# A change to a kernel

A Trainium2 kernel in Tile. Each change is traced through the code before it is run; then its result is given, and at the end why.

## The inputs

From the reference program:

~~~python
D_MODEL = 1024
BATCH = 1
SEQ = 1024
DEPTH = 2
DEC_BATCH = 8
DEC_SEQ = 8
PAST_LEN = 8192
PAGE_SIZE = 128
N_PAIRS = DEPTH // 2
A_WIDTH = D_MODEL // 2
CONV_WIDTH = 3
B_WIDTH = D_MODEL // 2
HEAD_SIZE = 64
B_HEADS = B_WIDTH // HEAD_SIZE
DECAY_LORA = 64
AAA_LORA = 64
C_WIDTH = D_MODEL // 2
POOL_WINDOWS = (2, 4, 8, 16)
POOL_GROUPS = len(POOL_WINDOWS)
POOL_GROUP_DIM = C_WIDTH // POOL_GROUPS
POOL_HIST = max(POOL_WINDOWS) - 1
D_WIDTH = D_MODEL // 2
CHUNK = 128
D_GROUPS = 4
D_GROUP_DIM = D_WIDTH // D_GROUPS
SHIFT_COLS = 3 * B_WIDTH + DECAY_LORA + AAA_LORA
EVEN_COLS = 4 * A_WIDTH + SHIFT_COLS + B_WIDTH
ODD_COLS = 2 * C_WIDTH + 3 * D_WIDTH
RMS_EPS = 1e-6
LN_EPS = 1e-5
GN_EPS = 64e-5
kernel_name = "hybrid_conv_rwkv7_pool_chunkmlp_step"
_drawn_inputs = setup_inputs
def setup_inputs(seed: int = 0) -> dict:
    key = jax.random.key(seed)
    ks = jax.random.split(key, 32)
    nrm = lambda i, shape, s=1.0: s * jax.random.normal(ks[i], shape, jnp.float32)
    return {
        "x_prompt": nrm(0, (BATCH, SEQ, D_MODEL)),
        "x_sample": nrm(1, (DEC_BATCH, DEC_SEQ, D_MODEL)),
        "state_conv": nrm(2, (N_PAIRS, DEC_BATCH, CONV_WIDTH - 1, A_WIDTH)),
        "state_shift": nrm(3, (N_PAIRS, DEC_BATCH, SHIFT_COLS)),
        "state_wkv": nrm(4, (N_PAIRS, DEC_BATCH, B_HEADS, HEAD_SIZE, HEAD_SIZE), 0.3),
        "state_pool": nrm(5, (N_PAIRS, DEC_BATCH, POOL_HIST, C_WIDTH)),
        "norm_w": 1.0 + nrm(6, (DEPTH, D_MODEL), 0.1),
        "final_norm_w": 1.0 + nrm(7, (D_MODEL,), 0.1),
        "w_in_even": nrm(8, (N_PAIRS, D_MODEL, EVEN_COLS), D_MODEL ** -0.5),
        "conv_w": nrm(9, (N_PAIRS, CONV_WIDTH, A_WIDTH), CONV_WIDTH ** -0.5),
        "shift_mu": jax.random.uniform(ks[10], (N_PAIRS, SHIFT_COLS), jnp.float32),
        "w0": 0.5 + nrm(11, (N_PAIRS, B_WIDTH), 0.5),
        "w2": nrm(12, (N_PAIRS, DECAY_LORA, B_WIDTH), 0.5 * DECAY_LORA ** -0.5),
        "a0": nrm(13, (N_PAIRS, B_WIDTH), 0.1),
        "a2": nrm(14, (N_PAIRS, AAA_LORA, B_WIDTH), 0.5 * AAA_LORA ** -0.5),
        "k_k": 0.85 + nrm(15, (N_PAIRS, B_WIDTH), 0.1),
        "k_a": 1.0 + nrm(16, (N_PAIRS, B_WIDTH), 0.1),
        "r_k": nrm(17, (N_PAIRS, B_HEADS, HEAD_SIZE), 0.1),
        "gn_g": 1.0 + nrm(18, (N_PAIRS, B_WIDTH), 0.1),
        "gn_b": nrm(19, (N_PAIRS, B_WIDTH), 0.01),
        "w_out_even": nrm(20, (N_PAIRS, A_WIDTH + B_WIDTH, D_MODEL), (A_WIDTH + B_WIDTH) ** -0.5),
        "w_in_odd": nrm(21, (N_PAIRS, D_MODEL, ODD_COLS), D_MODEL ** -0.5),
        "pool_w": nrm(22, (N_PAIRS, POOL_GROUPS, POOL_GROUP_DIM, POOL_GROUP_DIM), POOL_GROUP_DIM ** -0.5),
        "pool_scale": 1.0 + nrm(23, (N_PAIRS, C_WIDTH), 0.1),
        "v_ln_g": 1.0 + nrm(24, (N_PAIRS, D_WIDTH), 0.1),
        "v_ln_b": nrm(25, (N_PAIRS, D_WIDTH), 0.01),
        "spatial_w": nrm(26, (N_PAIRS, D_GROUPS, CHUNK, CHUNK), CHUNK ** -0.5),
        "spatial_b": 1.0 + nrm(27, (N_PAIRS, D_GROUPS, CHUNK), 0.1),
        "w_out_odd": nrm(28, (N_PAIRS, C_WIDTH + D_WIDTH, D_MODEL), (C_WIDTH + D_WIDTH) ** -0.5),
    }
def setup_inputs(seed=0):
    import zlib
    import numpy as np
    out = dict(_drawn_inputs(seed))
    spreads = {}
    factors = {'gn_b': 8.0, 'v_ln_b': 5.621}
    for name, (base, spread) in spreads.items():
        noise = np.random.default_rng([zlib.crc32(name.encode()), seed]).standard_normal(out[name].shape)
        drawn = base * np.exp(spread * noise) if base else spread * noise
        out[name] = __import__('jax').numpy.asarray(drawn.astype(out[name].dtype))
    for name, factor in factors.items():
        out[name] = (out[name] * factor).astype(out[name].dtype)
    return out
~~~

## The kernel

This version passes the check below. Parts that the changes do not touch are left out, as marked.

~~~python
import numpy as np
import concourse.bass as bass
import concourse.tile as tile
from concourse import mybir
F32 = mybir.dt.float32
F32R = mybir.dt.float32r
AF = mybir.ActivationFunctionType
ALU = mybir.AluOpType
AX = mybir.AxisListType
PSUM = bass.MemoryType.PSUM
DRAM = bass.MemoryType.DRAM
KT = 8
RB = 10
# ... lines 14 to 19 stand in the diff
PV = {}
_o = 0
for _n, _w in (("norm0", 8), ("norm1", 8), ("normf", 8), ("mu", 13), ("k_k", 4), ("k_a", 4), ("r_k", 4),
               ("a0", 4), ("gn_g", 4), ("gn_b", 4), ("cw0", 4), ("cw1", 4), ("cw2", 4),
               ("pscale", 4), ("ln_g", 4), ("ln_b", 4), ("w0", 4)):
# ... lines 25 to 29 left out
for _n, _w in (("ident", 128), ("mG", 128), ("mGm", 128), ("mGs", 128), ("half", 1), ("halfm", 1), ("bd", 2),
               ("bd128", 128), ("bmask", 8), ("tri128", 128), ("icnt", 64)):
# ... lines 32 to 34 left out
def constants():
# ... lines 36 to 40 left out
    put("ident", np.eye(128))
    j = np.arange(64)
    si, ti = (i % 64)[:, None], j[None]
    half = np.where(i < 64, -0.5, 1.0)[:, None]
    g = np.concatenate([half * (si < ti), half * (si <= ti)], 1)
    put("mG", g)
    put("mGm", np.roll(g, 64, 0))
    put("mGs", g * np.tile(si // 8 == ti // 8, (1, 2)))
# ... lines 49 to 51 left out
    put("bd128", (i[:, None] // 64 == i[None] // 64))
# ... lines 53 to 60 left out
def build(nc, tc, a):
# ... lines 62 to 64 left out
    def pool(name, bufs=1, space=None, es=ctx, **kw):
        if space is not None:
            kw["space"] = space
        return es.enter_context(tc.tile_pool(name=name, bufs=bufs, **kw))
    def mk(p, shape, name, bufs=1, dt=F32):
        return p.tile(list(shape), dt, name=name, tag=name, bufs=bufs)
    V, A, G, PE = nc.vector, nc.scalar, nc.gpsimd, nc.tensor
    mm, tt, stt = PE.matmul, V.tensor_tensor, V.scalar_tensor_tensor
# ... lines 73 to 79 left out
    def C(name, rows=128):
        o, w = CS[name]
        return cst[:rows, o:o + w]
    def P(name, j):
        o, w = PV[name]
        return pv[:, o + j:o + j + 1]
    ident = C("ident")
    nhalf = mk(cpool, [128, 8], "nhalf")
    G.memset(nhalf, 0.5)
    nc.scalar.dma_start(pv, a["pv"])
    A.mul(nhalf, nhalf, -1.0)
    a0h = mk(cpool, [128, 4], "a0h")
    V.tensor_scalar(a0h, pv[:, PV["a0"][0]:PV["a0"][0] + 4], 0.5, None, ALU.mult)
    w0h = mk(cpool, [128, 4], "w0h")
    V.tensor_scalar(w0h, pv[:, PV["w0"][0]:PV["w0"][0] + 4], 0.5, None, ALU.mult)
    kah = mk(cpool, [128, 4], "kah")
    V.tensor_scalar(kah, pv[:, PV["k_a"][0]:PV["k_a"][0] + 4], 0.5, None, ALU.mult)
    kah1 = mk(cpool, [128, 4], "kah1")
    V.tensor_scalar(kah1, pv[:, PV["k_a"][0]:PV["k_a"][0] + 4], -0.5, 1.0, ALU.mult, ALU.add)
    kkbd = mk(cpool, [128, 4, 2], "kkbd")
# ... lines 100 to 103 left out
    G.memset(go_on, 1.0)
    G.memset(go_on[:, ::64], 0.0)
    onesc = mk(cpool, [128, 2], "onesc")
    G.memset(onesc, 1.0)
    urgent = tc.high_priority
# ... lines 109 to 111 left out
    def weight(src):
        out = []
        for q in range(2):
            raw = mk(wpool, [128, 4, 128], "wraw", 4)
            with tc.issue_after(first["x"].pop(0) if len(first["x"]) > 1 else first["x"][0]):
                nc.sync.dma_start(raw, src[:, 4 * q:4 * q + 4, :])
            hi = mk(wpool, [128, 4, 128], "whi", WB, F32R)
            lo = mk(wpool, [128, 4, 128], "wlo", WB, F32R)
            with tc.high_priority():
                A.copy(hi, raw)
                tt(lo, raw, hi.bitcast(F32), ALU.subtract)
# ... lines 123 to 135 stand in the diff
            step(x)
    def finish():
        while streams:
            step(min(streams, key=lambda x: x[0]))
    def product(ps, w, h, c0, n):
        for k in range(KT):
            wh, wl = w[k // 4]
            hh, hl = h[k]
            mm(ps, wh[:, k % 4, :], hh[:, c0:c0 + n], start=k == 0, stop=False)
            mm(ps, wh[:, k % 4, :], hl[:, c0:c0 + n], start=False, stop=False)
            mm(ps, wl[:, k % 4, :], hh[:, c0:c0 + n], start=False, stop=k == KT - 1)
            if k in (3, 7):
                half_done()
    def split_to(hi, lo, x):
        A.copy(hi, x)
        tt(lo, x, hi.bitcast(F32), ALU.subtract)
    def token_rstd(acc, n, ms, psp, pname, pb=2):
        ng = (n + 127) // 128
        ss = mk(psp, [128, 512], pname, pb)
        for g in range(ng):
            t = min(128, n - 128 * g)
            mm(ss[:t, g:g + 1], acc[:, 128 * g:128 * g + t], onesc[:, 0:1], start=True, stop=True)
        for g, k, t in ((0, n // 128, 128), (n // 128, 1, n % 128)):
            if t:
                V.tensor_scalar(ms[:t, g:g + k], ss[:t, g:g + k], 1.0 / 1024, RMS_EPS, ALU.mult, ALU.add)
                G.tensor_tensor(ms[:t, g:g + k], ms[:t, g:g + k], nhalf[:t, 0:k], ALU.pow)
    def spread_rstd(ms, n, sp, psp, pname, dname="d", rstd=None, pb=2):
        ng = (n + 127) // 128
        rx = mk(sp, [128, 384], dname, 1).rearrange("p (g t) -> p g t", g=3)
        rt = mk(psp, [128, 512], pname, pb)
        for g, k, t in ((0, n // 128, 128), (n // 128, 1, n % 128)):
            if t:
                V.tensor_copy(rx[:t, g:g + k, :], ms[:t, g:g + k].unsqueeze(2).broadcast_to([t, k, 128]))
        for g in range(ng):
            t = min(128, n - 128 * g)
            PE.transpose(rt[:, 128 * g:128 * g + t], rx[:t, g, :], ident[:t, :t])
        if rstd is None:
            rstd = mk(sp, [128, 384], "rms_r", 1)
# ... lines 174 to 179 left out
    rw = pool("rw", es=l0)
    pc = pool("pc", 4, space=PSUM, es=l0)
    spare = [1, 0, 0]
    def psum_d(n):
        t = mk(pc, [128, 512], "pp", 4) if spare and spare.pop() else mk(pd, [128, 512], "dn", 2)
        return t[:, :n]
# ... lines 186 to 189 left out
    V.tensor_scalar(kkn_, pv[:, PV["k_k"][0]:PV["k_k"][0] + 4], -1.0, None, ALU.mult)
# ... lines 191 to 194 left out
    G.memset(pcarry, 0.0)
    def raw_h(B):
        n, c0 = B.n, B.c0
        acc, h, xs = mk(cpool, [128, 384], "acc"), [], []
        for q in range(3):
            t = mk(rw, [128, 8, 128], "GT", 6).rearrange("p a b -> p (a b)")
            for k in range(3 * q, min(3 * q + 3, KT)):
# ... lines 202 to 205 left out
                A.mul(hi[:, :n], x, P("norm0", k))
                stt(lo[:, :n], x, P("norm0", k), hi.bitcast(F32)[:, :n], ALU.mult, ALU.subtract)
                h.append((hi, lo))
                xs.append(x)
                if k == 1:
                    first["x"] = [getattr(ld, "ins", ld)]
        first["x"].append(getattr(ld, "ins", ld))
        with tc.issue_after(getattr(ld, "ins", ld)):
            nc.sync.dma_start(cst, a["cst"])
        for k, x in enumerate(xs):
            if k == 0:
                sqi = act(acc[:, :n], x, AF.Square)
            else:
                sq = tmp()
                sqi = act(sq[:, :n], x, AF.Square)
                tt(acc[:, :n], acc[:, :n], sq[:, :n], ALU.add)
        with tc.issue_after(getattr(sqi, "ins", sqi)):
            nc.scalar.dma_start(wa2, a["wa2"])
            nc.scalar.dma_start(shst, a["shift"])
            nc.scalar.dma_start(cvst, a["conv"])
# ... lines 226 to 237 stand in the diff
        acc = mk(cpool, [128, 384], "acc")
        for k in range(KT):
            x = mk(ev, [128, 384], "x", 6)
            nc.sync.dma_start(x[:, :n], a["xT"][k, :, c0:c0 + n])
            if k == 0:
                act(acc[:, :n], x[:, :n], AF.Square)
            else:
                sq = mk(ev, [128, 384], "d", 1)
                act(sq[:, :n], x[:, :n], AF.Square)
                tt(acc[:, :n], acc[:, :n], sq[:, :n], ALU.add)
        B.acc = acc
    def rms_token(B):
        B.ms0 = mk(ev, [128, 4], "rms_m", 2)
        token_rstd(B.acc, B.n, B.ms0, pd, "dn")
    def rms_spread(B):
        B.rstd = spread_rstd(B.ms0, B.n, ev, pd, "dn")
    def rms_h(B):
        n, c0 = B.n, B.c0
        h = []
        for k in range(KT):
            x = mk(ev, [128, 384], "x", 6)
            nc.sync.dma_start(x[:, :n], a["xT"][k, :, c0:c0 + n])
            with urgent():
                stt(x[:, :n], x[:, :n], P("norm0", k), B.rstd[:, :n], ALU.mult, ALU.mult)
            hi = mk(ring, [128, 384], "hi", RB, F32R)
            lo = mk(ring, [128, 384], "lo", RB, F32R)
            with urgent():
                split_to(hi[:, :n], lo[:, :n], x[:, :n])
            h.append((hi, lo))
# ... lines 267 to 277 stand in the diff
        else:
            A.copy(q[:, 1:1 + n], ps)
        if B.i == 0:
            G.memset(q[:, 0:1], 0.0)
        else:
            G.tensor_copy(q[:, 0:1], carry[:, j:j + 1])
        d = mk(ev, [128, 384], "d", 1)
        tt(d[:, :n], q[:, 0:n], q[:, 1:1 + n], ALU.subtract)
        if B.i == 0:
            tt(d[:, 0:65:8], shst[:, j, :], q[:, 1:66:8], ALU.subtract)
            G.tensor_copy(shout[:, j, 0:8], q[:, 8:65:8])
        if B.i < 2:
            G.tensor_copy(carry[:, j:j + 1], q[:, n:n + 1])
# ... lines 291 to 315 stand in the diff
        for p in range(4):
            w = weight(a["win0"][29 + p])
            ps = psum_d(n)
            product(ps, w, h, 0, n)
            z = mk(ev, [128, 384], "yst", 2)
            if B.i == 0:
                tt(z[:, :n], ps, B.rstd, ALU.mult)
            act(z[:, :n], z[:, :n] if B.i == 0 else ps, AF.Silu)
            nc.sync.dma_start(B.sz[:, p, :n], z[:, :n])
    def mixer_a(B, h, js):
# ... lines 326 to 329 left out
        def part(t):
            w = weight(a["win0"][t])
            ps = psum_d(n)
            product(ps, w, h, 0, n)
            return ps
        for j in js:
            ps = part(8 + j)
            ac = mk(ev, [128, 384], "ma", 3)
            with urgent():
                if smp:
                    tt(ac[:, :n], ps, B.rstd2, ALU.mult)
                else:
                    A.copy(ac[:, :n], ps)
# ... lines 343 to 345 left out
            with urgent():
                G.tensor_copy(up[:, 0:2], pcarry[:, j, :])
                tt(up[:, 2:2 + npr], ps[:, s0:], ac[:, s0:n], ALU.mult)
                if smp:
                    us = mk(ev, [128, 8, 10], "us", 1)
                    G.tensor_copy(us[:, :, 0:2], cvst[:, j])
# ... lines 352 to 385 left out
    def tmp(name="tm", bufs=3):
        return mk(rw, [128, 512], name, bufs)
    def pp():
        return mk(pc, [128, 512], "pp", 4)
    def big4(name="iv"):
        return mk(rw, [128, 32, 32], name, 2)
    def v3(x, n=4):
        return x.rearrange("p (a b) -> p a b", a=n)
    def of_half(x, e, how="(p e) s t -> e s p t"):
        return x.rearrange(how, e=2)[e]
    def rwkv_begin(B):
# ... lines 397 to 399 left out
        B.ng = (n - s0) // 128
        B.gl = ([(0, 64, None)] if smp else []) + [(s0 + 128 * g, 128, g) for g in range(B.ng)]
        B.i0 = 1 if smp else 0
        B.nch = 2 * B.ng + B.i0
        B.PC = mk(rw, [128, 6, 4], "PC", 2)
        B.GT, B.BK, B.AR, B.XT = {}, {}, {}, {}
        B.bon = mk(dr, [128, 4, 384], f"bn{B.i}")
        B.vd = mk(dr, [384, 512], f"vd{B.i}")
        B.yr = mk(dr, [128, 4, 384], f"yr{B.i}")
        B.dl = mk(dr, [B.nch, 8, 64, 64], f"dl{B.i}")
    def rwkv_prep(B, t0, T, g):
        cols = slice(t0, t0 + T)
        nc_ = 8 if g is None else 2
        ng_ = 1 if g is None else 2
        Lc = T // nc_
        BK = B.BK[g] = mk(units, [128, 4, 2, 2, 64], "BK", 3)
        AR = B.AR[g] = mk(units, [128, 4, 2, 2, 64], "AR", 3)
        sb, sk, sa, sr = (X[:, :, 0:ng_, q, :] for X in (BK, AR) for q in (0, 1))
        def c4(x):
            return x.rearrange("p a (c s) -> p a c s", c=nc_)
        if g is None:
            m4 = lambda x: x[:, :, 0, :].rearrange("p a (c s) -> p a c s", c=8)
# ... lines 422 to 432 stand in the diff
            act(ta[:, s], ap[:, s], AF.Tanh, bias=a0h[:, p:p + 1], scale=0.5)
# ... lines 434 to 454 stand in the diff
        c4p = lt[:, :4 * T].rearrange("p (a c s) -> p a c s", a=4, c=nc_)
# ... lines 456 to 464 stand in the diff
        kkn = tmp("kkn", 1)[:, :4 * T]
# ... lines 466 to 472 stand in the diff
            act(kp[:, s], ta[:, s], AF.Identity, scale=kah[:, p:p + 1], bias=kah1[:, p:p + 1])
        tt(v3(kp), v3(kp), B.KS[:, :, cols], ALU.mult)
        stt(ta, ta, 1.0, kkn, ALU.add, ALU.mult)
        def scaled(x, q):
            x = x.rearrange("p (a c s) -> p a c s", a=4, c=nc_)
            if g is None:
                tt(m4((sb, sk)[q]), x, iP, ALU.mult)
            else:
# ... lines 481 to 495 stand in the diff
            for p in range(4):
                for e in range(2):
                    r = slice(64 * e, 64 * e + 64)
                    mm(gp[e][:, p * 128:(p + 1) * 128], BK[r, p, c, :, :].rearrange("p a s -> p (a s)"),
                       AR[r, p, c, :, :].rearrange("p a s -> p (a s)"), start=True, stop=True)
            for e in range(2):
                tt(GT[:, e::2, :], v3(gp[e]), m[e].unsqueeze(1).broadcast_to([128, 4, 128]), ALU.mult)
            B.GT[ci] = GT
            i = 0 if g is None else B.i0 + ci
            if g is None:
                nc.gpsimd.dma_start(B.dl[i].rearrange("h s t -> s h t"), GT[0:64, :, 0:64])
# ... lines 507 to 533 stand in the diff
        Q = 2 * n8
        Lb = big4()
        for (t0, T, g) in B.gl:
            lo, k = (0, 1) if g is None else (i0 + 2 * g, 2)
# ... lines 538 to 541 left out
        X = big4()
        G.memset(X[:Q], 0.0)
        G.memset(X[:Q].rearrange("p a b -> p (a b)")[:, 0:1024:33], 1.0)
        prod = mk(rw, [128, 256], "prod")
        for q in range(31):
            k, r = q + 1, 31 - q
            o = X[:Q, 0:k, k:32]
            pr = prod[:Q, 0:k * r].rearrange("p (k r) -> p k r", k=k)
            tt(pr, X[:Q, 0:k, q:q + 1].broadcast_to([Q, k, r]),
               Lb[:Q, q:q + 1, k:32].broadcast_to([Q, k, r]), ALU.mult)
            tt(o, o, pr, ALU.add)
# ... lines 553 to 556 left out
        V.tensor_copy(Xn[:n8], X[:n8].rearrange("p k i -> p i k"))
        B.dn = mk(dr, [nch, 8, 32, 32], f"dn{B.i}")
        nc.gpsimd.dma_start(B.dn.rearrange("i h k t -> (i h) k t"), Xn[:n8])
    def rwkv_merge(B, g):
# ... lines 561 to 567 stand in the diff
        i = 2 * g + B.i0
# ... lines 569 to 575 stand in the diff
                j = 4 * c + p
                for e in range(2):
                    mm(qps[64 * e + 32:64 * e + 64, j * 32:j * 32 + 32],
                       B.GT[2 * g + c][64 * e:64 * e + 32, 2 * p + e, 32:64], X11[64 * e:64 * e + 32, j, :],
                       start=True, stop=True)
        qs = mk(rw, [128, 8, 32], "qs", 1)
# ... lines 582 to 588 stand in the diff
                r = slice(64 * e + 32, 64 * e + 64)
                mm(xps[64 * e:64 * e + 32, j * 32:j * 32 + 32], qs[r, j, :], XT[r, j, 32:64], start=True, stop=True)
        for e in range(2):
            r = slice(64 * e, 64 * e + 32)
            A.copy(XT[r, :, 32:64], v3(xps[r, 0:256], 8))
        for c in range(2):
            for e in range(2):
                r = slice(64 * e, 64 * e + 64)
                A.copy(B.GT[2 * g + c][r, e::2, 0:64], B.AR[g][r, :, c, 0, :])
    def vload(B, dst, l0_, e):
        nc.sync.dma_start(dst, B.vd[l0_:l0_ + 64, 256 * e:256 * e + 256].rearrange("s (p v) -> s p v", p=4))
# ... lines 600 to 602 left out
    def sample_parts(B):
        t = big4("i4").rearrange("p a b -> p (a b)")
        bkT, UV = v3(t[:, 0:512], 8), v3(t[:, 512:1024], 8)
        for e in range(2):
            vload(B, UV[64:128, e::2, :], 0, e)
        bps = pp()
        for p in range(4):
            PE.transpose(bps[:, p * 128:(p + 1) * 128], B.BK[None][:, p, 0, :, :].rearrange("p a s -> p (a s)"), ident)
        A.mul(bkT, v3(bps, 8), C("half"))
        return bkT, UV
    def chunk_parts(B, g, c):
# ... lines 614 to 616 left out
        bps = [pp(), pp()]
        for p in range(4):
            for e in range(2):
                r = slice(64 * e, 64 * e + 64)
                PE.transpose(bps[e][:, p * 64:(p + 1) * 64], B.BK[g][r, p, c, :, :].rearrange("p a s -> p (a s)"),
                             ident[r, r])
        for e in range(2):
            A.mul(bkT[:, :, e, :], v3(bps[e][:, 0:256]), C("halfm" if e else "half"))
        return bkT, UV
    def group_norm(yp, T):
# ... lines 627 to 630 left out
        yc = tmp("yc", 2)
        yc3 = v3(yc[:T], 8)
        tt(yc3, y3, sm[:T].unsqueeze(2).broadcast_to([T, 8, 64]), ALU.subtract)
        sq = tmp("iP", 1)
# ... lines 635 to 641 left out
    def group_out(B, yc, t0, T):
        bz = tmp()[:, :4 * T]
        nc.sync.dma_start(v3(bz), B.bon[:, :, t0:t0 + T])
        z = tmp()[:, :4 * T]
        nc.sync.dma_start(v3(z), B.sz[:, :, t0:t0 + T])
        ft = pp()
        if T == 64:
            for p in range(4):
                PE.transpose(ft[:, p * T:(p + 1) * T], yc[:T, p * 128:(p + 1) * 128], ident[:T, :T])
        else:
            for c in range(2):
                for p in range(4):
                    for e in range(2):
                        r, q = slice(64 * e, 64 * e + 64), p * T + 64 * c
                        j = (4 * c + p) * 64
                        mm(ft[r, q:q + 64], yc[r, j:j + 64], ident[r, r], start=True, stop=True)
        y = tmp("iP", 1)[:, :4 * T]
        for p in range(4):
            s = slice(p * T, (p + 1) * T)
            act(y[:, s], ft[:, s], AF.Identity, scale=P("gn_g", p), bias=P("gn_b", p))
        tt(y, y, bz, ALU.add)
        tt(y, y, z, ALU.mult)
        nc.sync.dma_start(B.yr[:, :, t0:t0 + T], v3(y))
    def rwkv_chunk(B, g, c, parts, yps):
        l0_ = B.gl[g + B.i0][0] + 64 * c
        XT, AR, GT = B.XT[g], B.AR[g], B.GT[2 * g + c]
# ... lines 668 to 671 left out
        if SV is None:
            SV = mk(rw, [128, 4, 2, 64], "SV", 2)
            for e in range(2):
                G.memset(SV[half[e], :, e, :], 0.0)
        if (g, c) == (0, 0):
            vload2(B, SV, l0_)
        def cols(p, q=0):
            return slice(q + 64 * p, q + 64 * p + 64)
        rps = mk(pc, [128, 512], "pch", 1)
        for p, e in heads:
            mm(rps[half[e], cols(p)], GT[:, 2 * p + e, 0:64], SV[:, p, e, :], start=True, stop=True)
        RH = mk(rw, [128, 4, 64], "RH", 1)
        A.copy(RH, v3(rps[:, 0:256]))
# ... lines 685 to 704 stand in the diff
            s3 = v3(sps[half[e], 0:256])
            tt(s3, s3, SV[half[e], :, e, :], ALU.add)
            tt(SVn[half[e], :, e, :], s3, B.PC[half[e], 2 * g + c, :].unsqueeze(2).broadcast_to([64, 4, 64]), ALU.mult)
        if not last:
# ... lines 709 to 713 left out
    def rwkv_sample(B):
        GT, AR = B.GT[4], B.AR[None]
        def s0(p):
            t = tmp()
            nc.sync.dma_start(t, a["wkv"][2 * p:2 * p + 2].rearrange("e k b v -> (e k) (b v)"))
            return v3(t, 8)
        ab = mk(rw, [128, 8, 128], "GT", 6).rearrange("k (p e) (q t) -> k p e q t", e=2, q=2)
        G.memset(ab, 0.0)
        for e in range(2):
            A.copy(ab[64 * e:64 * e + 64, :, e], AR[64 * e:64 * e + 64, :, 0])
# ... lines 724 to 737 stand in the diff
                for e in range(2):
                    x = ra[u][v, :, :, e, :, t]
                    A.copy(r1[0:64, 4 * u + e:4 * u + 4:2].rearrange("v p (b t) -> v p b t", b=4)[:, :, :, t],
# ... lines 741 to 792 stand in the diff
        h = []
        for k in range(KT):
            x = mk(ev, [128, 384], *(("x", 6) if B.i == 0 else ("ma", 3)))
# ... lines 796 to 799 left out
            h.append((hi, lo))
        acc = None
        for t in range(8):
            if t in norms:
                norm1(norms[t])
            w = weight(a["wout0"][t])
            ps = psum_d(n)
            product(ps, w, h, 0, n)
# ... lines 808 to 811 left out
            with urgent():
                tt(x[:, :n], ps, x[:, :n], ALU.add)
                if t == 0:
                    acc = mk(cpool, [128, 384], "acc")
                    act(acc[:, :n], x[:, :n], AF.Square)
                else:
                    sq = mk(ev, [128, 384], "d", 1)
                    act(sq[:, :n], x[:, :n], AF.Square)
                    tt(acc[:, :n], acc[:, :n], sq[:, :n], ALU.add)
            xd = mk(dr, [128, 384], f"xd{B.i}_{t}")
            nc.sync.dma_start(xd[:, :n], x[:, :n])
            x1dr[(B.i, t)] = xd
        late.append((B, acc))
# ... lines 825 to 832 left out
    for i in range(3):
        B = Blk()
        B.i, (B.c0, B.n) = i, BLK[i]
        Bs.append(B)
# ... lines 837 to 840 left out
    def recur(B):
        merged = [0]
        B.done = 0
        def merge():
            for t0, T, g in B.gl:
# ... lines 846 to 875 stand in the diff
        return merge(), chain()
    def prep(B, before=None):
# ... lines 878 to 904 stand in the diff
    rms_token(b2)
    mixer_a(b1, hs[1], (1, 2))
# ... lines 907 to 919 stand in the diff
    nc.scalar.dma_start(a["shout"], shout)
    nc.scalar.dma_start(a["cvout"], cvout)
# ... lines 922 to 928 left out
    def norm1(B):
        n, c0 = B.n, B.c0
        r = spread_rstd(B.ms, n, hp, pl, "pl", "rx", pb=PLB)
        for k in range(KT):
            x = mk(hp, [128, 384], "xn", 3)
            nc.sync.dma_start(x[:, :n], x1dr[(B.i, k)][:, :n])
            stt(x[:, :n], x[:, :n], P("norm1", k), r[:, :n], ALU.mult, ALU.mult)
            split_to(*h1[B.i][k], x[:, :n])
    out_proj0(b2, {1: b0, 2: b1})
    l0r.close()
    e1p = pool("e1p", es=l1, side="right", reuse_waits="tile")
    plst = mk(e1p, [128, 4, 8, 15], "plst")
    nc.scalar.dma_start(plst, a["poolst"])
    pw = mk(e1p, [128, 4, 128], "pw")
    nc.scalar.dma_start(pw, a["pool_w"])
    ws = mk(e1p, [128, 4, 128], "ws")
    nc.scalar.dma_start(ws, a["spT"])
    wss = mk(e1p, [64, 4, 64], "wss")
    G.memset(wss, 0.0)
    for b in range(8):
        nc.scalar.dma_start(wss[8 * b:8 * b + 8, :, 8 * b:8 * b + 8], a["spT"][0:8, :, 0:8])
    tt(ws, ws, C("tri128").unsqueeze(1).broadcast_to([128, 4, 128]), ALU.mult)
    tt(wss, wss, C("tri128")[0:64, 0:64].unsqueeze(1).broadcast_to([64, 4, 64]), ALU.mult)
    cb = mk(e1p, [128, 4, 128], "cb")
    nc.scalar.dma_start(cb, a["spb"].partition_broadcast(128))
    cbs = mk(e1p, [128, 4, 64], "cbs")
# ... lines 955 to 960 left out
    lnb = mk(e1p, [64, 512], "lnb")
    nc.scalar.dma_start(lnb, a["ln_b"].partition_broadcast(64))
    def dense1(src, h, evac, bs=None):
        w = weight(src)
        for B in bs or Bs:
            ps = psum_d(B.n)
            product(ps, w, h[B.i], 0, B.n)
            with urgent():
                evac(B, ps)
    def big():
        return mk(e1p, [128, NT], "big", 10)
    vt = [big() for g in range(4)]
    def v_in(gs, bs):
        for g in gs:
            dense1(a["win1"][12 + g], h1, lambda B, ps: A.copy(vt[g][:, B.c0:B.c0 + B.n], ps), bs)
    v_in((0,), (b0,))
    late_rstd(pl, "pl", PLB)
    v_in((0,), (b1,))
    with urgent():
        norm1(b2)
    v_in((1,2), (b0, b1))
    v_in((0, 1,2), (b2,))
    v_in((3,), Bs)
    ps = mk(pl, [128, 512], "pl", None)
    mm(ps, ones, ws.rearrange("p g t -> p (g t)"), start=True, stop=True)
    for g in range(4):
        stt(cb[:, g, :], ps[:, g * 128:(g + 1) * 128], P("ln_b", g), cb[:, g, :], ALU.mult, ALU.add)
    ps = mk(pl, [128, 512], "pl", None)
    mm(ps[:, 0:256], ones[0:64], wss.rearrange("p g t -> p (g t)"), start=True, stop=True)
    for g in range(4):
        stt(cbs[:, g, :], ps[:, g * 64:(g + 1) * 64], P("ln_b", g), cbs[:, g, :], ALU.mult, ALU.add)
    MX = [big() for g in range(4)]
    def ln_a(ti):
        T, c0 = (64, 0) if ti == 0 else (128, 64 + 128 * (ti - 1))
# ... lines 995 to 1007 stand in the diff
            tt(vn, vh[:64], lng, ALU.mult)
            tt(vn, vn, lnb, ALU.add)
            nc.sync.dma_start(a["vout"], vn)
        return T, c0, vh
    def ln_b(T, c0, vh):
        mp = mk(pl, [128, 512], "pl", None)
# ... lines 1014 to 1029 stand in the diff
        cz = big()
        dense1(a["win1"][4 + g], h1, lambda B, ps: act(cz[:, B.c0:B.c0 + B.n], ps, AF.Silu))
        ep = mk(e1p, [128, 15 + 1024], "ep", 1)
        es = mk(e1p, [128, 8, 23], "es", 1)
        G.memset(ep[:, 0:15], 0.0)
        G.tensor_copy(es[:, :, 0:15], plst[:, g])
        def evp(B, ps):
            if B.i == 0:
                A.copy(es[:, :, 15:23], ps[:, 0:64].rearrange("p (b t) -> p b t", b=8))
                A.copy(ep[:, 15:15 + 256], ps[:, 64:320])
            else:
                A.copy(ep[:, 15 + B.c0 - 64:15 + B.c0 - 64 + B.n], ps)
        dense1(a["win1"][g], h1, evp)
        return cz, ep, es
    def windows(g, ep, es):
        G.tensor_copy(plo[:, g, 0:8, :], es[:, :, 8:23])
        G.tensor_copy(plo[:, g, 8, :], ep[:, 1024:1039])
        wp, wsm = ep, es
        for lv in range(g + 1):
            d = 1 << lv
            f = 2 * d - 1
            w2_ = mk(e1p, [128, 15 + 1024], "wp", 2)
            tt(w2_[:, f:], wp[:, f:], wp[:, f - d:1039 - d], ALU.add)
            s2_ = mk(e1p, [128, 8, 23], "wsm", 2)
            tt(s2_[:, :, f:], wsm[:, :, f:], wsm[:, :, f - d:23 - d], ALU.add)
# ... lines 1055 to 1057 left out
        stt(pl_[:, 64:], wp[:, 15:], 1.0 / w, ep[:, 15:], ALU.mult, ALU.subtract)
        t16 = mk(e1p, [128, 16], "t16", 1)
# ... lines 1060 to 1062 left out
        stt(pl_[:, 0:64].rearrange("p (b t) -> p b t", b=8), wsm[:, :, 15:], 1.0 / w, es[:, :, 15:],
            ALU.mult, ALU.subtract)
        return pl_
    def pool_out(g, cz, pl_):
        yc = big()
        y1.append(yc)
        for B in Bs:
            ps = mk(pl, [128, 512], "pl", None)[:, :B.n]
            mm(ps, pw[:, g, :], pl_[:, B.c0:B.c0 + B.n], start=True, stop=True)
# ... lines 1072 to 1078 stand in the diff
            pool_out(*last)
        last = g, cz, windows(g, ep, es)
    for g in range(4):
        if g == 0:
            pool_out(*last)
        def evz(B, ps):
            z = mk(e1p, [128, 384], "dz", 2)
            act(z[:, :B.n], ps, AF.Silu)
            tt(MX[g][:, B.c0:B.c0 + B.n], MX[g][:, B.c0:B.c0 + B.n], z[:, :B.n], ALU.mult)
        dense1(a["win1"][16 + g], h1, evz)
        def evu(B, ps):
            s = slice(B.c0, B.c0 + B.n)
            tt(MX[g][:, s], ps, MX[g][:, s], ALU.mult)
            if g == 3:
                yhl[B.i] = pairs(B)
                for k in range(KT):
                    split_to(*yhl[B.i][k], y1[k][:, s])
        y1.append(MX[g])
        dense1(a["win1"][8 + g], h1, evu, (b1, b2, b0))
    nc.scalar.dma_start(a["plout"], plo)
    x2 = [big() for t in range(8)]
    accs = [mk(e1p, [128, 384], f"acc2_{i}") for i in range(3)]
    def evo(t, B, ps):
        x = mk(e1p, [128, 384], "x1s", 2)
        nc.sync.dma_start(x[:, :B.n], x1dr[(B.i, t)][:, :B.n])
        xx = x2[t][:, B.c0:B.c0 + B.n]
        tt(xx, ps, x[:, :B.n], ALU.add)
        acc = accs[B.i]
        if t == 0:
            act(acc[:, :B.n], xx, AF.Square)
        else:
            sq = mk(e1p, [128, 384], "sq1", 2)
            act(sq[:, :B.n], xx, AF.Square)
            tt(acc[:, :B.n], acc[:, :B.n], sq[:, :B.n], ALU.add)
    def final_token(B):
        B.msf = mk(e1p, [128, 4], "rms_m", 2)
        token_rstd(accs[B.i], B.n, B.msf, pl, "pl", PLB)
    def final(B):
        r = spread_rstd(B.msf, B.n, hp, pl, "pl", "rx", pb=PLB)
        s = slice(B.c0, B.c0 + B.n)
        for k in range(KT):
            y = x2[k][:, s]
            stt(y, y, P("normf", k), r[:, :B.n], ALU.mult, ALU.mult)
            nc.sync.dma_start(a["yT"][k, :, s], y)
    for t in range(8):
        dense1(a["wout1"][t], yhl, lambda B, ps: evo(t, B, ps), (b1, b2))
    for t in range(8):
        for B, x, y in ((b1, 1, 2), (b2, 4, 6)):
# ... lines 1127 to 1130 left out
        dense1(a["wout1"][t], yhl, lambda B, ps: evo(t, B, ps), (b0,))
    final_token(b0)
    final(b0)
# ... lines 1134 to 1172 left out
def results(r):
    y = r["yT"].reshape(1024, NT).T
    yp = y[64:].reshape(1, 1024, 1024)
    ys = y[:64].reshape(8, 8, 1024)
# ... lines 1177 to 1199 left out
~~~

## The check

Each version is built for the chip and then run in the instruction-level simulator with its race detector on. The run must end, and the outputs must be finite and agree with the reference within bounds. A version can fail by a data race, a semaphore race, a deadlock, NaN or inf, wrong values, a read of memory that it has not written, or a refusal by the build. The simulator fills memory that was never written with NaN and refuses most reads of bytes that still belong to an earlier tile. Tile gives a tile its slot at its first write; tiles of one tag take their slots in the order in which the code first writes them, while other ready work may be reordered; a deadlock over slots is found when the kernel is built.

## Change 1, to the kernel above

~~~diff
--- before.py
+++ after.py
@@ -14,6 +14,8 @@
 WB = 4
 PLB = 6
 NT = 1088
+D = (1, 3, 6, 1)
+PLAN = {"sample": 32, "prep": (14, 84, 146), "recur": (82, 149, 208)}
 BLK = ((0, 320), (320, 384), (704, 384))
 KAPPA = float(np.exp(-0.5))
 RMS_EPS, LN_EPS, GN_EPS = 1e-6, 1e-5, 64e-5
@@ -123,13 +125,15 @@
             out.append((hi, lo))
         return out
     streams, halves = [], [0]
-    def weave(gen, after=0, rate=1.0):
-        streams.append([halves[0] + after, rate, gen])
+    def weave(gen, at):
+        streams.append([at, gen])
     def step(x):
-        with tc.high_priority():
-            if next(x[2], 0) is not None:
-                streams.remove(x)
-        x[0] += x[1]
+        with tc.high_priority(tc.cur_priority - tc.cur_priority // 10 - 20):
+            d = next(x[1], None)
+        if d is None:
+            streams.remove(x)
+        else:
+            x[0] += d
     def half_done():
         halves[0] += 1
         while streams and (x := min(streams, key=lambda x: x[0]))[0] <= halves[0]:
@@ -226,12 +230,12 @@
         B.ms0 = mk(ev, [128, 4], "rms_m", 2)
         def rstd():
             token_rstd(acc, n, B.ms0, pc, "pp", 4)
-            yield
+            yield 1
             spread_rstd(B.ms0, n, ev, pc, "pp", "d", XTs[2].rearrange("p a b -> p (a b)"), 4)
             B.rstd = XTs[2].rearrange("p a b -> p (a b)")[:, :n]
             B.rstd2 = XTs[1].rearrange("p a b -> p (a b)")[:, :n]
             act(B.rstd2, B.rstd, AF.Square)
-        weave(rstd(), 1)
+        weave(rstd(), 3)
         return h
     def rms_stat(B):
         n, c0 = B.n, B.c0
@@ -267,11 +271,13 @@
         return h
     class Blk:
         pass
-    def shift_tile(B, j, h):
+    def shift_product(B, j, h):
+        w = weight(a["win0"][16 + j])
+        ps = psum_d(B.n)
+        product(ps, w, h, 0, B.n)
+        return ps
+    def shift_tile(B, j, ps):
         n = B.n
-        w = weight(a["win0"][16 + j])
-        ps = psum_d(n)
-        product(ps, w, h, 0, n)
         q = mk(ev, [128, 385], "q", 2)
         if B.i == 0:
             tt(q[:, 1:1 + n], ps, B.rstd, ALU.mult)
@@ -291,25 +297,29 @@
         else:
             G.tensor_copy(shout[:, j, 8:9], q[:, n:n + 1])
         return q, d
-    def shifted(B, j, h, out):
+    def shifted(B, j, ps, out):
         with urgent():
-          q, d = shift_tile(B, j, h)
-          stt(out, d[:, :B.n], P("mu", j), q[:, 1:1 + B.n], ALU.mult, ALU.add)
+            q, d = shift_tile(B, j, ps)
+            stt(out, d[:, :B.n], P("mu", j), q[:, 1:1 + B.n], ALU.mult, ALU.add)
     def in_proj_qkv(B, h):
         n = B.n
         B.S28 = mk(ev, [128, 384], "s28")
-        shifted(B, 12, h, B.S28[:, :n])
+        ps = shift_product(B, 12, h)
+        ps4 = shift_product(B, 4, h) if B.i == 0 else None
+        shifted(B, 12, ps, B.S28[:, :n])
         B.tw = mk(ev, [64, 384], "tw")
         act(B.tw[:, :n], B.S28[0:64, :n], AF.Tanh)
         B.KS = mk(units, [128, 4, 384], "KS")
         B.R = mk(units, [128, 4, 384], "R")
         B.Vt = mk(units, [128, 4, 384], "V")
         for p in range(4):
-            shifted(B, 4 + p, h, B.KS[:, p, :n])
-        for p in range(4):
-            shifted(B, p, h, B.R[:, p, :n])
-        for p in range(4):
-            shifted(B, 8 + p, h, B.Vt[:, p, :n])
+            if p or ps4 is None:
+                ps4 = shift_product(B, 4 + p, h)
+            shifted(B, 4 + p, ps4, B.KS[:, p, :n])
+        for p in range(4):
+            shifted(B, p, shift_product(B, p, h), B.R[:, p, :n])
+        for p in range(4):
+            shifted(B, 8 + p, shift_product(B, 8 + p, h), B.Vt[:, p, :n])
     def in_proj_bz(B, h):
         n = B.n
         B.sz = mk(dr, [128, 4, 384], f"zd{B.i}")
@@ -422,11 +432,20 @@
         else:
             m4 = lambda x: x
         g4 = lambda x: x.rearrange("p (a c s) -> p a c s", a=4, c=ng_)
+        sq = tmp("kkn", 1)[:, :4 * T]
+        act(v3(sq), B.KS[:, :, cols], AF.Square)
         ap, lw = pp(), pp()
         for p in range(4):
             s = slice(p * T, (p + 1) * T)
             mm(ap[:, s], wa2[64:128, p * 128:(p + 1) * 128], B.S28[64:128, cols], start=True, stop=True)
             mm(lw[:, s], wa2[0:64, p * 128:(p + 1) * 128], B.tw[:, cols], start=True, stop=True)
+        yield D[0]
+        ssp = pp()
+        for p in range(4):
+            mm(ssp[:T, 2 * p:2 * p + 2], sq[:, p * T:(p + 1) * T], kkbd[:, p, :], start=True, stop=True)
+        rna = mk(rw, [128, 8], "rn", 2)
+        V.tensor_scalar(rna[:T], ssp[:T, 0:8], 1e-24, None, ALU.max)
+        G.tensor_tensor(rna[:T], rna[:T], nhalf[:T], ALU.pow)
         ta = mk(rw, [128, 512], "ta", 1)[:, :4 * T]
         for p in range(4):
             s = slice(p * T, (p + 1) * T)
@@ -434,21 +453,11 @@
         def slot(e, q):
             r = slice(64 * e, 64 * e + 64)
             return r, BK[r, :, :, q ^ e, :]
-        sq = tmp("kkn", 1)[:, :4 * T]
-        act(v3(sq), B.KS[:, :, cols], AF.Square)
-        ssp = pp()
-        for p in range(4):
-            mm(ssp[:T, 2 * p:2 * p + 2], sq[:, p * T:(p + 1) * T], kkbd[:, p, :], start=True, stop=True)
-        rna = mk(rw, [128, 8], "rn", 2)
-        V.tensor_scalar(rna[:T], ssp[:T, 0:8], 1e-24, None, ALU.max)
-        G.tensor_tensor(rna[:T], rna[:T], nhalf[:T], ALU.pow)
-        yield
         lt = tmp()
         for p in range(4):
             s = slice(p * T, (p + 1) * T)
             act(lt[:, s], lw[:, s], AF.Tanh, bias=w0h[:, p:p + 1], scale=0.5)
         V.tensor_scalar(lt[:, :4 * T], lt[:, :4 * T], 1.0, None, ALU.add)
-        yield
         V.tensor_tensor_scan(lt[:, :4 * T], go_on8 if g is None else go_on, lt[:, :4 * T], 0.0, ALU.mult, ALU.add)
         Pp = mk(rw, [128, 520], "Pp", 1)[:, :4 * nc_ * (Lc + 1)].rearrange("p (a c s) -> p a c s", a=4, c=nc_)
         G.memset(Pp[:, :, :, 0:1], 1.0)
@@ -456,9 +465,9 @@
         act(Pp[:, :, :, 1:], c4p, AF.Exp, scale=-0.5 * KAPPA)
         iP = tmp("iP", 1)[:, :4 * T].rearrange("p (a c s) -> p a c s", a=4, c=nc_)
         act(iP, c4p, AF.Exp, scale=0.5 * KAPPA)
-        yield
         x = tmp()
         A.copy(v3(x[:T], 8), rna[:T].unsqueeze(2).broadcast_to([T, 8, 64]))
+        yield D[1]
         rT = pp()
         for p in range(4):
             PE.transpose(rT[:, p * T:(p + 1) * T], x[:T, p * 128:(p + 1) * 128], ident[:T, :T])
@@ -466,7 +475,6 @@
         for p in range(4):
             stt(v3(kkn)[:, p, :], rT[:, p * T:(p + 1) * T], kkn_[:, p:p + 1], B.KS[:, p, cols], ALU.mult, ALU.mult)
         kv4 = kkn.rearrange("p (a c s) -> p a c s", a=4, c=nc_)
-        yield
         kp = tmp()[:, :4 * T]
         for p in range(4):
             s = slice(p * T, (p + 1) * T)
@@ -481,15 +489,13 @@
                 for e in range(2):
                     r, o = slot(e, q)
                     tt(o, x[r], iP[r], ALU.mult)
-        yield
+        tt(m4(sa), kv4, Pp[:, :, :, 0:Lc], ALU.mult)
         scaled(ta, 0)
-        tt(m4(sa), kv4, Pp[:, :, :, 0:Lc], ALU.mult)
-        yield
         scaled(kp, 1)
         tt(m4(sr), c4(B.R[:, :, cols]), Pp[:, :, :, 1:], ALU.mult)
         m = [C("mGs")] * 2 if g is None else [C("mG"), C("mGm")]
         for c in range(ng_):
-            yield
+            yield D[2 + c]
             ci = 4 if g is None else 2 * g + c
             gp = [pp(), pp()]
             GT = mk(rw, [128, 8, 128], "GT", 6)
@@ -507,27 +513,29 @@
             else:
                 for e in range(2):
                     nc.gpsimd.dma_start(of_half(B.dl[i], e), GT[64 * e:64 * e + 64, e::2, 0:64])
-        yield
         if g is None:
             B.PCs = mk(rw, [128, 4, 8], "PCs")
             V.tensor_copy(B.PCs, Pp[:, :, :, Lc])
         else:
             V.tensor_copy(B.PC[:, 2 * g:2 * g + 2].rearrange("k c p -> k p c"), Pp[:, :, :, Lc])
-        yield
         for p in range(4):
             stt(v3(kp)[:, p, :], v3(kp)[:, p, :], P("r_k", p), B.R[:, p, cols], ALU.mult, ALU.mult)
-        bon = pp()
-        mm(bon[:, :4 * T], C("bd128"), kp, start=True, stop=True)
-        bv = tmp()[:, :4 * T]
-        tt(v3(bv), B.Vt[:, :, cols], v3(bon[:, :4 * T]), ALU.mult)
-        nc.sync.dma_start(B.bon[:, :, cols], v3(bv))
-        yield
-        vps = pp()
-        for p in range(4):
-            PE.transpose(vps[:T, p * 128:(p + 1) * 128], B.Vt[:, p, cols], ident)
-        vt = tmp()
-        A.copy(vt[:T].rearrange("t (e p v) -> t p e v", e=2, p=4), vps[:T].rearrange("t (p e v) -> t p e v", e=2, p=4))
-        nc.sync.dma_start(B.vd[cols, :], vt[:T])
+        def tail():
+            yield 1
+            bon = pp()
+            mm(bon[:, :4 * T], C("bd128"), kp, start=True, stop=True)
+            bv = tmp()[:, :4 * T]
+            tt(v3(bv), B.Vt[:, :, cols], v3(bon[:, :4 * T]), ALU.mult)
+            nc.sync.dma_start(B.bon[:, :, cols], v3(bv))
+            yield 1
+            vps = pp()
+            for p in range(4):
+                PE.transpose(vps[:T, p * 128:(p + 1) * 128], B.Vt[:, p, cols], ident)
+            vt = tmp()
+            A.copy(vt[:T].rearrange("t (e p v) -> t p e v", e=2, p=4),
+                   vps[:T].rearrange("t (p e v) -> t p e v", e=2, p=4))
+            nc.sync.dma_start(B.vd[cols, :], vt[:T])
+        weave(tail(), halves[0])
     def rwkv_inverse(B):
         nch, i0 = B.nch, B.i0
         n8 = nch * 8
@@ -561,7 +569,7 @@
         if g is None:
             t = B.XT[None] = XTs[2]
             nc.sync.dma_start(t[0:64], B.dl[0].rearrange("h k t -> k h t"))
-            yield
+            yield 1
             return
         XT = B.XT[g] = XTs[g]
         X11 = mk(rw, [128, 8, 32], "x11", 1)
@@ -569,7 +577,7 @@
         for e in range(2):
             nc.sync.dma_start(X11[64 * e:64 * e + 32], B.dn[i:i + 2].rearrange("i (p e) u s -> e u (i p) s", e=2)[e])
             nc.sync.dma_start(XT[64 * e:64 * e + 64], B.dl[i:i + 2].rearrange("i (p e) k t -> e k (i p) t", e=2)[e])
-        yield
+        yield 1
         qps = pp()
         for c in range(2):
             for p in range(4):
@@ -582,7 +590,7 @@
         for e in range(2):
             r = slice(64 * e + 32, 64 * e + 64)
             A.copy(qs[r], v3(qps[r, 0:256], 8))
-        yield
+        yield 1
         xps = pp()
         for j in range(8):
             for e in range(2):
@@ -685,20 +693,20 @@
         for p, e in heads:
             mm(yps[half[e], cols(p, 256 * c)], AR[half[e], p, c, 1, :], SV[half[e], p, e, :],
                start=p == 0, stop=False, skip_group_check=True)
-        yield
+        yield 1
         ups = mk(pc, [128, 512], "pch", 1)
         for p, e in heads:
             mm(ups[half[e], cols(p)], XT[half[e], 4 * c + p, :], RH[half[e], p, :], start=True, stop=True)
         for e in range(2):
             A.copy(UV[half[e], :, e, :], v3(ups[half[e], 0:256]))
-        yield
+        yield 1
         sps = mk(pc, [128, 512], "pch", 1)
         for p, e in heads:
             mm(sps[half[e], cols(p)], bkT[:, p, e, :], UV[:, p, e, :], start=True, stop=True)
         for p, e in heads:
             mm(yps[half[e], cols(p, 256 * c)], GT[:, 2 * p + e, 64:128], UV[:, p, e, :], start=False, stop=True,
                skip_group_check=True)
-        yield
+        yield 1
         SVn = mk(rw, [128, 4, 2, 64], "SV", 2)
         last = (g, c) == (B.ng - 1, 1)
         for e in range(2):
@@ -724,14 +732,14 @@
         ra = [pp(), pp()]
         ra = [x.rearrange("v (p b e q t) -> v p b e q t", p=2, b=4, e=2, q=2) for x in ra]
         for p in range(4):
-            yield
+            yield 1
             S0 = s0(p)
             for b in range(4):
                 mm(ra[p // 2][:, p % 2, b], S0[:, 2 * b:2 * b + 2, :].rearrange("k b v -> k (b v)"),
                    ab[:, p, :, :, 16 * b:16 * b + 16], start=True, stop=True)
-        yield
+        yield 1
         r1 = v3(tmp(), 8)
-        ys = v3(mk(rw, [128, 256], "prod"))
+        ys = mk(rw, [128, 4, 64], "RH", 1)
         for u in range(2):
             for o in range(2):
                 v, t = slice(64 * o, 64 * o + 64), slice(8 * o, 8 * o + 8)
@@ -741,52 +749,52 @@
                            x[:, :, :, 0, :])
                     A.copy(ys[64 * e:64 * e + 64, 2 * u:2 * u + 2].rearrange("v p (b t) -> v p b t", b=4)[:, :, :, t],
                            x[:, :, :, 1, :])
-        yield
+        yield 1
         bkT, UV = sample_parts(B)
         G.memset(UV[0:64], 0.0)
-        yield
+        yield 1
         rq = pp()
         for hd in range(8):
             o = rq[0:64, hd * 64:hd * 64 + 64]
             mm(o, r1[0:64, hd, :], ident[0:64, 0:64], start=True, stop=False)
             mm(o, GT[:, hd, 0:64], UV[:, hd, :], start=False, stop=True)
-        yield
+        yield 1
         r2 = v3(tmp(), 8)
         A.copy(r2[0:64], v3(rq[0:64], 8))
+        yield max(1, PLAN["recur"][0] - halves[0])
         for _ in rwkv_merge(B, None):
-            yield
+            yield 1
         up = pp()
         XT = B.XT[None]
         for hd in range(8):
             mm(up[0:64, hd * 64:hd * 64 + 64], XT[0:64, hd, :], r2[0:64, hd, :], start=True, stop=True)
         A.copy(UV[0:64], v3(up[0:64], 8))
-        yield
+        yield 1
         yps = pp()
         for hd in range(8):
             p, e = divmod(hd, 2)
             mm(yps[64 * e:64 * e + 64, p * 64:p * 64 + 64], UV[:, hd, :], GT[:, hd, 64:128], start=True, stop=True)
         tt(ys, v3(yps[:, 0:256]), ys, ALU.add)
-        yield
+        yield 1
         yt = pp()
         for p in range(4):
             PE.transpose(yt[0:64, p * 128:(p + 1) * 128], ys[:, p, :], ident)
         yc = group_norm(yt, 64)
-        for _ in range(6):
-            yield
-        group_out(B, yc, 0, 64)
-        for p in range(4):
-            yield
+        for p in range(4):
             S0 = s0(p)
-            sp = pp()
             exs = [tmp(), tmp()]
             for e in range(2):
                 tt(v3(exs[e], 8), UV[:, 2 * p + e:2 * p + e + 1, :].broadcast_to([128, 8, 64]),
                    C("bmask").unsqueeze(2).broadcast_to([128, 8, 64]), ALU.mult)
+            yield 1
+            sp = pp()
             for e in range(2):
                 mm(sp[64 * e:64 * e + 64], bkT[:, 2 * p + e, :], exs[e], start=True, stop=True)
             tt(S0, v3(sp, 8), S0, ALU.add)
             tt(S0, S0, B.PCs[:, p, :].unsqueeze(2).broadcast_to([128, 8, 64]), ALU.mult)
             nc.sync.dma_start(a["wkvs"][2 * p:2 * p + 2].rearrange("e k b v -> (e k) b v"), S0)
+        yield 1
+        group_out(B, yc, 0, 64)
     def out_proj0(B, norms={}):
         n = B.n
         c0 = BLK[B.i][0]
@@ -846,30 +854,31 @@
                 if g is not None:
                     yield from rwkv_merge(B, g)
                     merged[0] += 1
-                    yield
+                    yield 1
         def chain():
             while not merged[0]:
-                yield
+                yield 1
+            if B.i == 0:
+                yield 6
             parts, last = chunk_parts(B, 0, 0), None
             for g in range(B.ng):
                 while merged[0] <= g:
-                    yield
+                    yield 1
                 yps = mk(pc, [128, 512], "py", 1)
                 for c in range(2):
                     nx = None
                     if (g, c) != (B.ng - 1, 1):
                         nx = chunk_parts(B, g + c, 1 - c)
                     yield from rwkv_chunk(B, g, c, parts, yps)
-                    yield
+                    yield 1
                     if last is not None:
                         group_out(B, *last)
                         last = None
                     parts = nx
                 last = group_norm(yps, 128), B.gl[g + B.i0][0], 128
                 B.done += 1
-                yield
-            for _ in range(3):
-                yield
+                yield 1
+            yield 5
             group_out(B, *last)
             for p in range(4):
                 ydr[(B.i, 4 + p)] = B.yr[:, p, :]
@@ -878,27 +887,27 @@
         rwkv_begin(B)
         for q, x in enumerate(B.gl):
             while before is not None and before.done < min(q + 1, before.ng):
-                yield
+                yield 1
             yield from rwkv_prep(B, *x)
-            yield
+            yield 1
         rwkv_inverse(B)
     b0, b1, b2 = Bs
     hs.append(raw_h(b0))
     for p in range(4):
         V.tensor_scalar(kkbd[:, p, :], C("bd"), kk2[:, p:p + 1], None, ALU.mult)
-    weave(prep(b0), 27, 0.5)
+    weave(rwkv_sample(b0), PLAN["sample"])
+    for B, before in ((b0, None), (b1, b0), (b2, b1)):
+        weave(prep(B, before), PLAN["prep"][B.i])
+        for x in recur(B):
+            weave(x, PLAN["recur"][B.i])
     rwkv_in(b0)
     rms_stat(b1)
     mixer_a(b0, hs[0], (0,))
     rms_token(b1)
     mixer_a(b0, hs[0], (1, 2))
     rms_spread(b1)
-    weave(rwkv_sample(b0), 2)
     mixer_a(b0, hs[0], (3,))
     hs.append(rms_h(b1))
-    for x in recur(b0):
-        weave(x, 4)
-    weave(prep(b1, b0), 27, 0.5)
     rwkv_in(b1)
     rms_stat(b2)
     mixer_a(b1, hs[1], (0,))
@@ -907,13 +916,8 @@
     rms_spread(b2)
     mixer_a(b1, hs[1], (3,))
     hs.append(rms_h(b2))
-    for x in recur(b1):
-        weave(x, 8)
-    weave(prep(b2, b1), 27, 0.5)
     rwkv_in(b2)
     mixer_a(b2, hs[2], range(4))
-    for x in recur(b2):
-        weave(x, 4, 0.9)
     out_proj0(b0)
     out_proj0(b1)
     finish()
@@ -995,13 +999,13 @@
         ps = mk(pl, [128, 512], "pl", None)
         for g in range(4):
             PE.transpose(ps[:T, g * 128:(g + 1) * 128], vt[g][:, c0:c0 + T], ident)
-        st6 = mk(e1p, [128, 6], "st6", 2)
+        st6 = mk(e1p, [128, 6], "st6", 4)
         V.bn_stats(st6[:T], ps[:T])
-        mv = mk(e1p, [128, 2], "mv", 2)
+        mv = mk(e1p, [128, 2], "mv", 4)
         V.bn_aggr(mv[:T], st6[:T])
         V.tensor_scalar(mv[:T, 1:2], mv[:T, 1:2], LN_EPS, None, ALU.add)
         G.tensor_tensor(mv[:T, 1:2], mv[:T, 1:2], nhalf[:T, 0:1], ALU.pow)
-        vh = mk(e1p, [128, 512], "vh", 2)
+        vh = mk(e1p, [128, 512], "vh", 4)
         V.tensor_scalar(vh[:T], ps[:T], mv[:T, 0:1], mv[:T, 1:2], ALU.subtract, ALU.mult)
         if ti == 0:
             vn = mk(e1p, [64, 512], "vn")
@@ -1014,16 +1018,17 @@
         for g in range(4):
             rhs = wss[:, g, :] if T == 64 else ws[:, g, :]
             mm(mp[:, g * T:(g + 1) * T], vh[:T, g * 128:(g + 1) * 128], rhs, start=True, stop=True)
+        for g in range(4):
             c = cbs if T == 64 else cb
             stt(MX[g][:, c0:c0 + T], mp[:, g * T:(g + 1) * T], P("ln_g", g), c[:, g, :], ALU.mult, ALU.add)
     def layer_norm():
-        last = None
-        for ti in range(10):
-            nx = ln_a(ti) if ti < 9 else None
-            yield
-            if last:
-                ln_b(*last)
+        last = []
+        for q in range(6):
+            nx = [ln_a(ti) for ti in range(2 * q, min(2 * q + 2, 9))]
+            for x in last:
+                ln_b(*x)
             last = nx
+            yield 2
     y1, yhl = [], {}
     plo = mk(e1p, [128, 4, 9, 15], "plo")
     def pool_in(g):
@@ -1072,7 +1077,7 @@
             s = slice(B.c0, B.c0 + B.n)
             stt(yc[:, s], ps, P("pscale", g), cz[:, s], ALU.mult, ALU.mult)
     last = None
-    weave(layer_norm(), 1)
+    weave(layer_norm(), halves[0] + 1)
     for g in range(4):
         cz, ep, es = pool_in(g)
         if last:
~~~

### Trace

1. Hunks, in order.
- Constants `D`, `PLAN` added.
- `weave(gen, at)` takes an absolute half count; `step` adds the yielded number.
- `rstd()` woven at 3.
- `shift_product` split from `shift_tile`; for block 0 the product of tile 4 precedes the evacuation of tile 12 (PSUM "dn").
- `rwkv_prep`: `sq` first, most yields removed, the last part moved to a woven `tail()` that keeps `kp` ("tm", 3 slots) and reads `B.Vt`.
- `rwkv_merge`, `rwkv_chunk`, `recur`: yields carry 1, 5 or 6.
- `rwkv_sample`: `ys` goes from tag "prod" to "RH"; `exs` and `S0` ("tm") live across a yield; `group_out` moves last.
- Main: the sample, prep and `recur` streams are woven before `rwkv_in(b0)`, at `PLAN` times.
- Layer norm: `st6`, `mv`, `vh` go to 4 slots, tiles go in pairs; woven at `halves[0] + 1`.

2. The clock. `halves[0]` starts at 0 and grows only in `half_done()`, which `product` calls at `k in (3, 7)`. A product is thus two halves, and its second call happens inside `product`, before the caller evacuates `ps`. A stream runs when `x[0] <= halves[0]`.

3. Is `B.rstd` set before `shift_tile(b0, 12)` reads it? Product 12 gives halves 1 and 2, product 4 gives 3 and 4. At 3 `token_rstd` runs and `yield 1` sets 4; at 4 `spread_rstd` runs and `B.rstd` is assigned. `shifted(B, 12, ps, ...)` comes after both products. It closes. The two products take two "dn" slots (`spare` pops 0, 0), the next one "pp", so the early second product needs no third "dn" slot.

4. Order of block 0's projections in `in_proj_qkv`: products 12, 4, 5, 6, 7, 0, 1, 2, 3, 8, 9, 10, 11. They end at halves 2, 4, 6, 8, 10, 12, 14, 16, 18, 20, 22, 24, 26. The evacuation of each into `KS`, `R` or `Vt` is emitted after its second half (tile 12's after 4). The body of `rwkv_in` is left out; any product ahead of these would only make them later relative to the clock.

5. Prep of block 0 starts at 14. First stage: `act(v3(sq), B.KS[:, :, cols], AF.Square)` and the matmuls on `B.S28` and `B.tw`. KS tile 3 is evacuated after half 10, S28 and tw after half 4. These reads close. `yield D[0]` adds 1, so stage two is at 15.

6. Stage two at 15: `ssp` from `sq`, `rna`, `lt`, `Pp`, `iP`, `x`. All come from stage one or from this stage. `yield D[1]` adds 3, so stage three is at 18.

7. Stage three at 18 runs through `rT`, `kkn`, `kp`, `scaled(ta, 0)`, `scaled(kp, 1)` and `tt(m4(sr), c4(B.R[:, :, cols]), Pp[:, :, :, 1:], ALU.mult)` without a yield, since the three between `kv4` and `sr` are removed. Is all of `B.R` written by then? It reads all four p. R tile 0 is evacuated after 12, tile 1 after 14, tile 2 after 16. Tile 3 is written by `shifted(B, p, shift_product(B, p, h), B.R[:, p, :n])` with p = 3; its argument `shift_product` raises the count to 17 and then 18. At 18 `half_done` finds prep with `x[0] == 18` and runs stage three inside that product, so the read of `R[:, 3, 0:64]` is emitted before the write of `R[:, 3, :n]`. Tile records dependences in the order of the code, so the later write becomes a write after the read. High priority does not bring the write forward. `R` has its slot from tile 0's write, but bytes for p = 3 have no writer under that name. The before version started prep at 27, after all 13 tiles (26). This suspicion does not close.

8. The same for `Vt`. Stage four is at 18 + 6 = 24 (sample unit, `ng_ = 1`). It weaves `tail()` at 24; the tail's first step yields 1, and at 25 `tt(v3(bv), B.Vt[:, :, cols], v3(bon[:, :4 * T]), ALU.mult)` reads all four V tiles. V tiles 8, 9, 10 end at 20, 22, 24, and tile 11's product ends at 26. `Vt[:, 3]` is unwritten at 25. At 26 the transpose of `B.Vt[:, 3, cols]` is also emitted inside product 11, ahead of its evacuation. A second read of the same kind, later than step 7. Stage four's `stt(... P("r_k", p), B.R[:, p, cols] ...)` at 24 is late enough.

9. Block 1 for comparison. Assuming four parts per `mixer_a` tile (some lines are left out), its `rwkv_in` starts at 66, R ends at 84 and V at 92. Prep at 84 reads R at 88 at the earliest, and V later still; `before.done` delays it further. Block 2 at 146 waits for `b1.done`, whose recurrence starts only at 149. The fault belongs to block 0, which has no `before`.

10. Slots of "tm" in the sample's last loop. `S0` and two `exs` fill three slots over `yield 1`. Would another stream take a fourth and lead to a pp-order cycle? The sample resumes at 82, reaches the loop at 85 and leaves it at 89. Merges use "x11", "qs" and "pp", not "tm". Block 0's chain starts only after a merge and then `yield 6`, about 91. Block 0's prep ends near 49, and block 1's waits for `b0.done`. No fourth claimant is seen. Closed for the printed lines.

11. `ys` in "RH" with one slot lives from 37 to about 85. The other user, `rwkv_chunk`, allocates `RH` after about 91. "prod", which it left, is needed by `rwkv_inverse` around 49, so the move avoids a clash.

12. `XTs[2]` and `XTs[1]` carry `rstd` and `rstd2` of block 0. Under step 9's count their last reads end by 66, and merges overwrite from 82. `B.GT[4]` and `B.AR[None]` are set by 24, before the sample stream starts at 32. Both close.

13. Layer norm pairs: at most four `vh` are live, matching 4 slots. The growth in `e1p` is about 4 KiB per partition; the total cannot be formed because lines are left out.

14. Weighing. Steps 7 and 8 hold on every schedule, since they concern the order in which the code emits read and write. No build refusal or slot cycle was found ahead of them. The first one met should be the VectorE multiply for `sr`, taking 64 columns of `R[:, 3]` that have no earlier writer. The simulator fills such memory with NaN, so a report of NaN is the near alternative; the cause is a read of memory not yet written.

Verdict before the run: it reads memory that it has not written, or goes out of bounds (chance of passing: 5 in 100).

### Result

The version read memory that it had not written, or went out of bounds.

~~~text
RuntimeError: Attempt to read data for sbuf tensor R_299 (id: 74) accessed memory that's partially uninitialized
~~~

## Trying a fix

Step 7 found this fault: `R_299` is block 0's `B.R`. Its quarter p = 3 is emitted only after half 18 has already run prep's multiply for `sr`. "Partially uninitialized" fits three written quarters of four. Step 8 finds the same slip in `B.Vt` at halves 25 and 26. The set-off is 14 in `PLAN`; one later start mends both.

~~~diff
--- before.py
+++ after.py
@@ -16,5 +16,5 @@
 NT = 1088
 D = (1, 3, 6, 1)
-PLAN = {"sample": 32, "prep": (14, 84, 146), "recur": (82, 149, 208)}
+PLAN = {"sample": 32, "prep": (16, 84, 146), "recur": (82, 149, 208)}
 BLK = ((0, 320), (320, 384), (704, 384))
 KAPPA = float(np.exp(-0.5))
~~~

Prep now reads R at 20, after tile 3's evacuation at 18, and its tail reads V at 27, after tile 11's at 26. GT[4] is set at 26, before the sample stream at 32; the inverse comes near 51, before 82. New overlap at 39: `rq`, `ap`, `lw` and `bon` fill exactly four "pp" slots, and "tm" peaks at three. Left-out lines and faults that the early stop hid remain the risk. Chance of passing: 80 in 100.

The patched version passed the check.

The pass confirms that both reads now find written data: R at 20 and V at 27. The patch cures the fault. It gives up two halves of the early start of block 0's prep and keeps the rest of the change. No run tested the V fault alone; by the count, 15 would mend only R. That `in_proj_qkv` comes first in `rwkv_in` rests on left-out lines. The patched version was not run on a chip.

## Why change 1 failed

Tile records dependences in the order in which the code emits reads and writes, so a write emitted later cannot feed an earlier read. `half_done()` steps the woven streams inside `product`, before the caller emits the evacuation. Before the change prep started at 27, after all 13 products had ended at 26.

By the code a chip would be harmed too: it would multiply whatever bytes lie there and give wrong values (not run).

The trace in hindsight. The verdict named the real cause, and step 7 decided it. Its near alternative, a report of NaN, did not come.

The second fault, in step 8, recounts correctly: `Vt` is read at 25 and 26, while tile 11's evacuation follows 26. The first run stopped earlier, so it was never reported by itself. The patched version lacks it: there the tail is woven at 26 and reads `Vt` from 27.

One number is off. Step 10 says "about 91", repeated in step 11. The merge stream precedes the chain in the list and sets `merged[0]` at 84, so `yield 6` lands on 90. The conclusions hold, since the sample's loop ends at 89.

Step 9 rested on left-out lines, as it said. The message is of a read in the simulator, so the build had gone through. A deadlock over slots is found there, so the slots of steps 10, 11 and 13 caused none. The first run left open whether the values of step 12 come out right; the patched version, which keeps those lines, passed.

To carry over. When woven work is moved to fixed counts, set each stage's count against the count at which every slice it reads has been evacuated. Remember that the last half of a product fires before that product's own evacuation is emitted.
